# A change to a kernel

A Trainium2 kernel in raw Bass. Each change is traced through the code before it is run; then its result is given, and at the end why.

## The inputs

From the reference program:

~~~python
D_MODEL = 1024
BATCH = 1
SEQ = 1024
DEPTH = 1
CHUNK = 64
Q_BLOCK = 128
PLE_DIM = 256
D_FF = 4 * D_MODEL
EPS = 1e-6
GLA_HEADS = 4
GLA_DK = D_MODEL // 16
GLA_DV = D_MODEL // 8
GLA_GATE_RANK = 16
GLA_TAU = 16.0
GLA_WIDTH = GLA_HEADS * GLA_DV
MLA_HEADS = 8
MLA_NOPE = 64
MLA_ROPE = 32
MLA_V = 64
MLA_QK = MLA_NOPE + MLA_ROPE
MLA_Q_RANK = 256
MLA_KV_RANK = 128
MLA_WIDTH = MLA_HEADS * MLA_V
ROPE_THETA = 10000.0
D_MIX = GLA_WIDTH + MLA_WIDTH
IN_SPLITS = (GLA_HEADS * GLA_DK, GLA_HEADS * GLA_DK, GLA_WIDTH, GLA_GATE_RANK,
             GLA_WIDTH, MLA_Q_RANK, MLA_KV_RANK, MLA_ROPE)
D_IN = (GLA_HEADS * GLA_DK * 2 + GLA_WIDTH * 2 + GLA_GATE_RANK
        + MLA_Q_RANK + MLA_KV_RANK + MLA_ROPE)
POOL_WINDOWS = (2, 4, 8, 16)
N_POOL_GROUPS = len(POOL_WINDOWS)
POOL_WIDTH = D_MODEL // 2
POOL_GC = POOL_WIDTH // N_POOL_GROUPS
HEAD_DIM = 64
N_Q_HEADS = (D_MODEL // 2) // HEAD_DIM
N_KV_HEADS = 2
GROUP = N_Q_HEADS // N_KV_HEADS
WINDOW = 128
BLOCK = 128
def setup_inputs(seed=0):
    out = dict(first_inputs(seed))
    for name, value in second_inputs(seed + 1).items():
        if name != "x":
            out[name + "_2"] = value
    return out
def setup_inputs(seed=0):
    import zlib
    import numpy as np
    out = dict(_drawn_inputs(seed))
    spreads = {}
    factors = {'gla_gate_b': 2.89,
     'mla_q_norm': 6.879,
     'mla_kv_norm': 3.632,
     'qk_norm_q': 6.492,
     'qk_norm_k': 6.408,
     'ple_norm': 14.731,
     'b_ple_gate': 14.937,
     'b_in_2': 4.556,
     'attn_sinks_2': 8.0,
     'gla_gate_w2': 3.274,
     'gla_out_norm': 3.25}
    for name, (base, spread) in spreads.items():
        noise = np.random.default_rng([zlib.crc32(name.encode()), seed]).standard_normal(out[name].shape)
        drawn = base * np.exp(spread * noise) if base else spread * noise
        out[name] = __import__('jax').numpy.asarray(drawn.astype(out[name].dtype))
    for name, factor in factors.items():
        out[name] = (out[name] * factor).astype(out[name].dtype)
    return out
~~~

## The kernel

This version passes the check below. Parts that the changes do not touch are left out, as marked.

~~~python
import math
from contextlib import ExitStack
import concourse.bass as bass
import numpy as np
from concourse import mybir
F32 = mybir.dt.float32
F32R = mybir.dt.float32r
I32 = mybir.dt.int32
ACT = mybir.ActivationFunctionType
ALU = mybir.AluOpType
AX_X = mybir.AxisListType.X
P = 128
S = 1024
D = 1024
DT = D // P
HALF = 512
# ... lines 17 to 21 left out
MH, NOPE, ROPE, QKD = 8, 64, 32, 96
LEVELS = [32, 16, 8, 4, 2, 1]
PIECES = [(qt, c0, min((qt + 1) * P - c0, HALF)) for qt in range(WIN) for c0 in range(0, (qt + 1) * P, HALF)]
PIECES_T = [(half, kt, max(half * HALF, kt * P), (half + 1) * HALF - max(half * HALF, kt * P))
            for half in range(2) for kt in range(4 * half + 4)]
HD, NQ, NKV = 64, 8, 2
# ... lines 28 to 36 stand in the diff
def build(nc, t):
    ctx = ExitStack()
    with ctx:
        base = (nc.sbuf_base + 31) // 32 * 32
        nc.bump_sbuf(int(207.75 * 1024) + base - nc.sbuf_base)
        def at(name, shape, kb, dt=F32):
            return nc.alloc_sbuf_tensor_at(name, shape, dt, offset=base + int(kb * 1024))
        def sem(name):
            return ctx.enter_context(nc.semaphore(name))
        XB, PB, QB_, WB, TB, RB, CB = 0, 32, 96, 160, 184, 192, 204
        X = at("X", [P, DT, S], XB)
        opP_hi, opP_lo = at("opP_hi", [P, DT, S], PB, F32R), at("opP_lo", [P, DT, S], PB + 32, F32R)
        opQ_hi, opQ_lo = at("opQ_hi", [P, DT, S], QB_, F32R), at("opQ_lo", [P, DT, S], QB_ + 32, F32R)
        w_stage = at("w_stage", [P, 2, 1024], WB)
        w_hi, w_lo = at("w_hi", [P, 2, 1024], WB + 8, F32R), at("w_lo", [P, 2, 1024], WB + 16, F32R)
        T = at("T", [P, 2, S], TB)
        R = at("R", [P, S], RB)
        ssq = at("ssq", [P, S], RB + 4)
        sqs = at("sqs", [P, S], RB + 8)
        ones = at("ones", [P, P], CB)
        ident = at("ident", [P, P], CB + 0.5)
        col = at("col", [P, NCOL], CB + 1)
        small = at("small", [P, 64], CB + 1.5)
        eps_c, one_c, halfpi_c = small[:, 0:1], small[:, 1:2], small[:, 2:3]
# ... lines 61 to 63 left out
        Z = at("Z", [P, 16, S], QB_)
# ... lines 65 to 68 left out
        QE = [at("QE0", [P, 2, WIN, 2, CHUNK], QB_ + 40), at("QE1", [P, 2, WIN, 2, CHUNK], PB + 48)]
# ... lines 70 to 110 left out
        vb2 = at("vb2", [P, 2, 2, P], QB_ + 61)
        mask2 = at("mask2", [P, 2, 256], TB)
        qb2 = at("qb2", [P, 2, 4, P], RB + 8)
        wpool = at("wpool", [P, 4, P], RB + 4)
        icnt = at("icnt", [P, 4, 16], CB + 1.75)
# ... lines 116 to 121 stand in the diff
        w_landed = [sem("w_landed0"), sem("w_landed1")]
        w_hi_done, w_lo_done = sem("w_hi_done"), sem("w_lo_done")
        mm_done, evac_done = sem("mm_done"), sem("evac_done")
        operand_hi, operand_ready = sem("operand_hi"), sem("operand_ready")
        sq_done, ssq_done, stat_done, r_done = sem("sq_done"), sem("ssq_done"), sem("stat_done"), sem("r_done")
        x_landed = [sem(f"x_landed{k}") for k in range(DT)]
        x_back = [sem("x_back0"), sem("x_back1")]
        p_landed, cst_landed, ones_set = sem("p_landed"), sem("cst_landed"), sem("ones_set")
        pp_mm, pp_evac, pp_spilled = sem("pp_mm"), sem("pp_evac"), sem("pp_spilled")
        act_step, dve_step, pool_step = sem("act_step"), sem("dve_step"), sem("pool_step")
        relu_sq = sem("relu_sq")
        pp_back, gated, pp_used, x_upd = sem("pp_back"), sem("gated"), sem("pp_used"), sem("x_upd")
        y_stored = sem("y_stored")
        g = {n: sem("gla_" + n) for n in (
            "consts", "w2", "zero", "logit", "lin", "soft", "cum", "exps", "kdec", "ln", "tr", "trc", "upd", "states",
            "lexp", "lq", "lk", "lmm", "lcp", "out", "oraw", "sq", "nst", "rn", "sig", "gated", "normed", "fin")}
        m = {n: sem("mla_" + n) for n in (
            "w0", "w1", "wv", "misc", "consts", "stat", "r", "lat", "angle", "sin", "job", "jev", "sq", "rr", "nrm",
            "swap", "swn", "rope", "scores", "corner", "red", "mx", "st", "exp", "pv", "inv", "ofree", "krot", "ln")}
# ... lines 141 to 147 stand in the diff
            def __init__(self, eng, steps):
                self.eng, self.steps, self.n = eng, steps, 0
            def __call__(self, ins):
                ins.then_inc(self.steps, 1)
                self.n += 1
                self.eng.wait_ge(self.steps, self.n)
        def tile(ap, n):
            return ap[:, n, :] if isinstance(n, int) else ap[:, bass.ds(n, 1), :].rearrange("p a b -> p (a b)")
        def stream(eng, b0, n, body, n0=0, begun=0):
            with eng.Fori(begun, n // 2) as i:
                for j in range(2):
                    body(i * 2 + (b0 + j), i + b0 // 2, i * 2 + (n0 + j), j)
        def started(step):
            def body(b, turn, n, slot):
                return step(b, turn, n, slot, split_next=False)
            return body
        def normed(eng, b0, n, step, n0=0):
            started(step)(b0, b0 // 2, n0, 0)
            step(b0 + 1, b0 // 2, n0 + 1, 1)
            if n > 2:
                stream(eng, b0, n, step, n0, 1)
# ... lines 169 to 178 stand in the diff
            sp.wait_ge(evac_done, B_WOUT)
            def head_weights(h, slot):
                if not isinstance(h, int) or h >= 2:
                    sp.wait_ge(m["job"], h * 12 - 20)
                sp.dma_start(wq_h[:, slot, :], t["w_uq"][bass.ds(h * P, P), :]).then_inc(m[f"w{slot}"], 16)
                sp.dma_start(wk_h[:, slot, :], t["w_uk"][bass.ds(h * P, P), :]).then_inc(m[f"w{slot}"], 16)
            def swap(h, slot):
                sp.wait_ge(m["nrm"], h * 2 + 2)
                if not isinstance(h, int) or h >= 1:
                    sp.wait_ge(m["rope"], h)
                sp.dma_start(SW[64:80, :, :], QK[80:96, slot, :, :]).then_inc(m["swap"], 16)
                sp.dma_start(SW[80:96, :, :], QK[64:80, slot, :, :]).then_inc(m["swap"], 16)
# ... lines 191 to 199 left out
            sp.wait_ge(m["st"], 12 * MH + 1)
            def residual(k, turn, slot):
                if not isinstance(k, int):
                    sp.wait_ge(x_back[slot], turn * 16)
                sp.dma_start(tile(X, k), t["xT"][bass.ds(k * P, P), :]).then_inc(x_back[slot], 16)
            residual(0, 0, 0)
            residual(1, 0, 1)
            with sp.Fori(0, 3) as i:
# ... lines 208 to 218 stand in the diff
            pool.dma_start(col[:, :], t["cols"]).then_inc(cst_landed, 16)
            pool.dma_start(ident[:, :], t["ident"]).then_inc(cst_landed, 16)
            pool.dma_start(p_f[:, :, :], t["pT"].rearrange("(k p) n -> p k n", p=P)).then_inc(p_landed, 16)
            for k in range(DT):
                pool.dma_start(X[:, k, :], t["xT"][k * P:(k + 1) * P, :]).then_inc(x_landed[k], 16)
            pool.memset(ones[:, :], 1.0).then_inc(ones_set, 1)
            pool.memset(eps_c, EPS).then_inc(ones_set, 1)
# ... lines 226 to 229 left out
            pool.wait_ge(ssq_done, 9)
# ... lines 231 to 233 left out
            pool.wait_ge(stat_done, 1)
# ... lines 235 to 288 left out
            for sw, n in ((swq[:, :, :], 4), (swk[:, :].unsqueeze(1), 1)):
                pool.tensor_tensor(sw, sw, bc(tabS[:, :].unsqueeze(1), [P, n, S]), ALU.mult).then_inc(s["swn"], 1)
            pool.wait_ge(s["pool"], 4)
            pool.dma_start(mask2[:, :, :], t["mask2"]).then_inc(s["consts"], 16)
            pool.wait_ge(mm_done, B_WO2)
# ... lines 294 to 313 stand in the diff
            def w_high(b, turn, slot):
                act.wait_ge(w_landed[slot], turn * 16 + 16)
                if not isinstance(b, int) or b >= 2:
                    act.wait_ge(mm_done, b - 1)
                act.activation(w_hi[:, slot, :], w_stage[:, slot, :], ACT.Copy).then_inc(w_hi_done, 1)
            def settle(done=ones_set, value=4):
                act.wait_ge(done, value)
            def next_high(b, turn, slot):
                w_high(b + 1, turn + slot, 1 - slot)
            def square_free(norm, n):
                act.wait_ge(ssq_done, n + (9 * norm + 1))
            def square(src, norm, n, waited=False):
                if not waited:
                    square_free(norm, n)
                act.activation(sqs[:, :], src, ACT.Square).then_inc(sq_done, 1)
            def one(ap, n):
                return ap[:, n:n + 1] if isinstance(n, int) else ap[:, bass.ds(n, 1)]
            def high(hi, src, cbase, n):
                settle()
                act.activation(tile(hi, n), src, ACT.Copy, scale=one(col, n + cbase)).then_inc(operand_hi, 1)
            def inverse_root(norm, users_done):
                if users_done is not None:
                    act.wait_ge(evac_done, users_done)
                act.wait_ge(stat_done, norm + 1)
                link(act.activation(R[:, :], banks(4, 2), ACT.Ln, scale=1.0 / D, bias=eps_c))
                act.activation(R[:, :], R[:, :], ACT.Exp, scale=-0.5).then_inc(r_done, 1)
# ... lines 340 to 414 left out
            def evacuate(h, slot, j):
                bank, half = 6 + j % 2, slice(j % 2 * HALF, (j % 2 + 1) * HALF)
# ... lines 417 to 483 left out
            def mlp(b0, hi, count0, last_group_steps):
                def up(gi):
                    def body(b, turn, n, slot, split_next=True):
                        if split_next:
                            next_high(b, turn, slot)
                        act.wait_ge(relu_sq, gi * 8 + n + (count0 + 1))
                        settle()
                        act.activation(tile(hi, n), T[:, slot, :], ACT.Copy).then_inc(operand_hi, 1)
                    return body
# ... lines 493 to 505 left out
            def down1():
                def body(b, turn, n, slot):
                    next_high(b, turn, slot)
                    act.wait_ge(evac_done, b + 1)
                    square_free(2, n)
                    high(opQ_hi, tile(X, n), C_PLE, n)
                    square(tile(X, n), 2, n, True)
# ... lines 513 to 537 left out
            for gi in range(4):
                act.wait_ge(s["pmm"], gi + 1)
                act.activation(X[:, gi, :], banks(2 * (gi % 2), 2), ACT.Copy,
                               scale=col[:, C_POOLS + gi:C_POOLS + gi + 1]).then_inc(s["y"], 1)
# ... lines 542 to 604 left out
            def merged(i, first):
                for j in range(2):
                    for q in range(3):
# ... lines 608 to 612 left out
                        if q < 2:
                            act.wait_ge(evac_done, i * 6 + (B_MRG + o + 1))
                            settle()
                            act.activation(T[:, q, :], T[:, q, :], ACT.Sigmoid,
                                           bias=one(col, i * 2 + (C_BIN + 10 + 8 * q + j))).then_inc(s["sig"], 1)
            merged(0, True)
            with act.Fori(1, 4) as i:
                merged(i, False)
            for k in range(DT):
                act.wait_ge(s["mrg"], k + 2)
# ... lines 623 to 655 stand in the diff
            def w_low(b, turn, slot):
                v.wait_ge(w_hi_done, b + 1)
                v.tensor_tensor(w_lo[:, slot, :], w_stage[:, slot, :], w_hi[:, slot, :].bitcast(F32), ALU.subtract)\
                 .then_inc(w_lo_done, 1)
            def next_low(b, turn, slot):
                w_low(b + 1, turn, 1 - slot)
            def one(ap, n):
                return ap[:, n:n + 1] if isinstance(n, int) else ap[:, bass.ds(n, 1)]
            def low(hi, lo, src, count, n, cbase=None):
                v.wait_ge(operand_hi, n + (count + 1))
                h = tile(hi, n).bitcast(F32)
                if cbase is None:
                    ins = v.tensor_tensor(tile(lo, n), src, h, ALU.subtract)
                else:
                    ins = v.scalar_tensor_tensor(tile(lo, n), src, one(col, n + cbase), h, ALU.mult, ALU.subtract)
                ins.then_inc(operand_ready, 1)
            def add_square(norm, n):
                v.wait_ge(ssq_done, n + (9 * norm + 1))
                v.wait_ge(sq_done, n + (8 * norm + 1))
                v.tensor_tensor(ssq[:, :], ssq[:, :], sqs[:, :], ALU.add).then_inc(ssq_done, 1)
            def zero_squares(norm):
                if norm:
                    v.wait_ge(stat_done, norm)
                v.memset(ssq[:, :], 0.0).then_inc(ssq_done, 1)
# ... lines 680 to 755 left out
            def factors(lv):
# ... lines 757 to 764 left out
                for par in range(2):
                    r = slice(64 * par, 64 * par + 64)
                    dst = QE[lv % 2][r, :, :, par, :].rearrange("p a w t -> p (a w) t").rearrange("p x (n l) -> p x n l", l=size)
# ... lines 768 to 888 left out
                    v.tensor_tensor(gr, gr, o, ALU.mult).then_inc(g["fin"], 1)
# ... lines 890 to 944 left out
                def up(gi):
                    def body(b, turn, n, slot, split_next=True):
                        if split_next:
                            next_low(b, turn, slot)
                        v.wait_ge(mm_done, b + 1)
                        v.wait_ge(operand_hi, gi * 8 + n + (ready0 - 1))
                        tt = T[:, slot, :]
                        v.tensor_tensor(tt, banks(2 * slot, 2), R[:, :], ALU.mult).then_inc(evac_done, 1)
                        v.wait_ge(evac_done, b + 1)
                        v.scalar_tensor_tensor(tt, tt, 0.0, tt, ALU.max, ALU.mult).then_inc(relu_sq, 1)
                        v.wait_ge(relu_sq, gi * 8 + n + (count0 + 1))
                        v.wait_ge(operand_hi, gi * 8 + n + (ready0 + 1))
                        v.tensor_tensor(tile(lo, n), tt, tile(hi, n).bitcast(F32), ALU.subtract).then_inc(operand_ready, 1)
                    return body
# ... lines 959 to 974 left out
            def acc_down(b, turn, n, slot):
                next_low(b, turn, slot)
                v.wait_ge(mm_done, b + 1)
                v.tensor_tensor(tile(X, n), tile(X, n), banks(2 * slot, 2), ALU.add).then_inc(evac_done, 1)
            def first_down(b, turn, n, slot):
# ... lines 980 to 982 left out
            def down1():
                def body(b, turn, n, slot):
                    acc_down(b, turn, n, slot)
                    v.wait_ge(evac_done, b + 1)
                    low(opQ_hi, opQ_lo, tile(X, n), O_GATE, n, C_PLE)
                    add_square(2, n)
# ... lines 989 to 1015 left out
            def pooled(gi):
# ... lines 1017 to 1019 left out
                src, step, slot = u, 1, 0
                while step < width:
                    dst = T[:, slot, :]
# ... lines 1023 to 1025 left out
                    src, step, slot = dst, step * 2, 1 - slot
# ... lines 1027 to 1085 left out
            def merged(i, first):
                for j in range(2):
                    n = i * 2 + j
                    for q in range(2):
# ... lines 1090 to 1095 left out
                        v.wait_ge(mm_done, b + 1)
                        v.wait_ge(s["mrg"], n + 1)
                        v.tensor_tensor(T[:, q, :], banks(2 * (o % 2), 2), R[:, :], ALU.mult).then_inc(evac_done, 1)
# ... lines 1099 to 1101 left out
                    v.wait_ge(mm_done, b + 1)
                    v.wait_ge(s["sig"], n * 2 + 2)
                    v.tensor_tensor(T[:, 0, :], T[:, 0, :], banks(4, 2), ALU.mult).then_inc(s["ptmp"], 1)
                    v.tensor_tensor(T[:, 1, :], T[:, 1, :], banks(6, 2), ALU.mult).then_inc(s["ptmp"], 1)
                    v.wait_ge(s["ptmp"], n * 2 + 2)
                    v.sem_inc(evac_done, 1)
                    v.tensor_tensor(tile(X, n), T[:, 0, :], T[:, 1, :], ALU.add).then_inc(s["mrg"], 1)
            merged(0, True)
            with v.Fori(1, 4) as i:
                merged(i, False)
# ... lines 1112 to 1157 stand in the diff
                for x, k in enumerate(ks):
                    if ready is not None:
                        pe.wait_ge(operand_ready, ready(k))
                    wh = w_hi[:, wslot, wcols(k if by_tile else x)]
                    wl = w_lo[:, wslot, wcols(k if by_tile else x)]
                    for weight, operand in ((wh, hi), (wh, lo), (wl, hi)):
                        for half in range(2):
                            mm = pe.matmul(ps[:, psum + half, :], weight, operand[:, k, half * HALF:(half + 1) * HALF],
                                           start=(begin and x == 0 and weight is wh and operand is hi),
                                           stop=(end and x == len(ks) - 1 and weight is wl))
                return mm
            def wcols(x):
                return slice(x * P, (x + 1) * P)
            def dense(hi, lo, ready, ks=range(DT)):
                def body(b, turn, n, slot, split_next=True):
                    pe.wait_ge(w_lo_done, b + 1)
                    pe.wait_ge(evac_done, b - 1)
                    product(2 * slot, slot, wcols, hi, lo, ks, ready, True).then_inc(mm_done, 1)
                return body
            def statistic(norm):
                pe.wait_ge(ssq_done, 9 * norm + 9)
                if norm:
                    pe.wait_ge(r_done, norm)
                for half in range(2):
                    mm = pe.matmul(ps[:, 4 + half, :], ones[:, :], ssq[:, half * HALF:(half + 1) * HALF], start=True, stop=True)
                mm.then_inc(stat_done, 1)
# ... lines 1184 to 1254 left out
            def updates(pr):
                for c in range(NCH):
                    toks = slice(64 * (c % 2), 64 * (c % 2) + 64)
                    bank = 4 + 2 * (c % 2) + (c // 2) // 4
# ... lines 1259 to 1280 left out
            def outputs(h):
                pr, r = h // 2, slice(64 * (h % 2), 64 * (h % 2) + 64)
                for w in range(WIN):
                    dst = banks(2 * h, 2)[:, w * P:(w + 1) * P]
# ... lines 1285 to 1345 left out
            def scores_t(h, slot, more, u):
                half, kt, q0, width = PIECES_T[u]
# ... lines 1348 to 1356 left out
            def values(h, slot, u):
                half, kt, q0, width = PIECES_T[u]
# ... lines 1359 to 1392 left out
            def mlp(b0, norm, ahi, alo, a0, hhi, hlo, h0, first):
                up = dense(ahi, alo, lambda k: a0 + k + 1)
                def down(gi):
                    return dense(hhi, hlo, lambda k: gi * 8 + (h0 + k + 1))
                def run(gi, off, step):
                    with pe.Fori(0, 4) as i:
                        for j in range(2):
                            step(gi * 16 + i * 2 + (b0 + off + j), None, None, j)
                first(up)
                run(0, 8, down(0))
                with pe.Fori(1, 4) as gi:
                    run(gi, 0, up)
                    run(gi, 8, down(gi))
# ... lines 1406 to 1464 left out
            with pe.Fori(0, 4) as i:
                for j in range(2):
                    for q in range(2):
                        o = 3 * j + q
                        b = i * 6 + (B_MRG + o)
                        dense(opP_hi, opP_lo, None)(b, None, None, o % 2)
                    o = 3 * j + 2
                    b = i * 6 + (B_MRG + o)
                    pe.wait_ge(w_lo_done, b + 1)
                    pe.wait_ge(s["mrg"], i * 2 + (j + 1))
# ... lines 1475 to 1501 stand in the diff
    def blocks(w):
        k, n = w.shape
        return w.reshape(k // P, P, n // P, P).transpose(2, 1, 0, 3).reshape(n // P * P, k // P * P)
    w_in = f["w_in"][0]
    q, k, v, low, r, cq, ckv, kr = np.split(w_in, np.cumsum([256, 256, 512, 16, 512, 256, 128]), axis=1)
    z = np.zeros((D, 48), np.float32)
    misc = np.concatenate([low, z, kr, z[:, :32]], axis=1)
# ... lines 1509 to 1512 left out
    def mlp(up, down):
        u, out = blocks(up), []
        for gi in range(4):
            out += [u[gi * 1024:(gi + 1) * 1024], blocks(down[gi * 1024:(gi + 1) * 1024])]
        return out
# ... lines 1518 to 1525 left out
    stream = np.concatenate(
# ... lines 1527 to 1546 left out
    for lv, size in enumerate(LEVELS):
        tt = np.concatenate([np.arange(n * 2 * size + size, (n + 1) * 2 * size) for n in range(P // (2 * size))])
# ... lines 1549 to 1584 left out
~~~

## The check

Each version is built for the chip and then run in the instruction-level simulator with its race detector on. The run must end, and the outputs must be finite and agree with the reference within bounds. A version can fail by a data race, a semaphore race, a deadlock, NaN or inf, wrong values, a read of memory that it has not written, or a refusal by the build. The simulator fills memory that was never written with NaN and refuses most reads of bytes that still belong to an earlier tile.

## Change 1, to the kernel above

~~~diff
--- before.py
+++ after.py
@@ -28,9 +28,11 @@
 POOL_W = (2, 4, 8, 16)
 NEG = -1e30
 B_PP, B_WIN, B_WOUT, B_MLP1 = 0, 2, 18, 26
-B_GATE, B_WIN2, B_MRG, B_WO2, B_MLP2, B_END = 90, 98, 108, 132, 140, 204
-O_PP, O_WIN, O_WOUT, O_UP1, O_H1, O_GATE, O_WIN2, O_Y, O_WO2, O_UP2, O_H2 = (
-    0, 2, 10, 18, 26, 58, 66, 74, 82, 90, 98)
+B_GATE, B_WIN2, B_MRG, B_WO2 = 90, 98, 108, 132
+B_WO2B, B_UPA, B_UPB, B_DN0, B_G1, B_DNA, B_DNB, B_END = 140, 148, 156, 164, 172, 212, 220, 228
+STREAM_ROWS = ((26, 140, 0), (140, 156, 8), (156, 220, 16), (220, 228, 24))
+O_PP, O_WIN, O_WOUT, O_UP1, O_H1, O_GATE, O_WIN2, O_Y, O_WO2, O_H2 = (
+    0, 2, 10, 18, 26, 58, 66, 74, 82, 90)
 C_ATTN, C_MLP, C_PLE, C_BPLE, C_MIXPRE, C_MIXPOST, C_MLPPRE, C_MLPPOST = range(0, 64, 8)
 C_BIN, C_POOLS, C_GATEB, C_GOUT, C_QN, C_KVN, C_QKQ, C_QKK, C_SINK = 64, 90, 94, 96, 97, 99, 100, 101, 102
 NCOL = 110
@@ -116,6 +118,10 @@
         m8, e8, d8, r8 = (small[:, 48 + 0:56], small[:, 56:64], small[:, 8:16], small[:, 16:24])
         nm8 = small[:, 24:32]
         Xre = at("Xre", [P, DT, S], PB + 32)
+        mix_sum, mix_sq = at("mix_sum", [P, HALF], RB + 4), at("mix_sq", [P, HALF], RB + 6)
+        res_sum, res_sq = at("res_sum", [P, HALF], RB + 8), at("res_sq", [P, HALF], RB + 10)
+        mix_r = [T[:, 1, HALF:S], T[:, 0, HALF:S]]
+        end_r = [R[:, 0:HALF], R[:, HALF:S]]
         ps = ctx.enter_context(nc.psum_tensor("ps", [P, 8, HALF], F32))
         def banks(a, n):
             return ps[:, a:a + n, :].rearrange("p a b -> p (a b)")
@@ -141,7 +147,11 @@
         s = {n: sem("swa_" + n) for n in (
             "consts", "z", "pool", "ptmp", "pmm", "y", "vtr", "vtc", "zero", "swap", "rope", "swn", "blk", "vb", "qk", "sc", "mx",
             "exp", "den", "tra", "tca", "pv", "on", "otr", "otc", "spill", "sig", "mrg", "mt", "sqsum", "scaled")}
-        fin, normed_out, x2_spilled = [sem("fin0"), sem("fin1")], sem("normed_out"), sem("x2_spilled")
+        x2_spilled, ya_stored = sem("x2_spilled"), sem("ya_stored")
+        n4 = {n: sem("mix_" + n) for n in ("sq", "sum", "stat", "ln", "r", "scaled", "x2")}
+        n5 = {n: sem("res_" + n) for n in ("hi", "ready", "sq", "sum", "stat", "ln", "r")}
+        n6 = {n: sem("end_" + n) for n in ("sq", "sum", "stat", "ln", "r", "normed", "out")}
+        h0 = {n: sem("ffa_" + n) for n in ("relu", "hi", "ready")}
         def bc(ap, shape):
             return ap.to_broadcast(shape)
         class Link:
@@ -169,10 +179,11 @@
         block = ctx.enter_context(nc.Block())
         @block.sync
         def _(sp):
-            def load(b, turn, n, slot):
+            def load(b, turn, n, slot, rows_back=0):
                 if not (isinstance(b, int) and b < 2):
                     sp.wait_ge(w_lo_done, b - 1)
-                sp.dma_start(w_stage[:, slot, :], t["w_stream"][bass.ds(b * P, P), :]).then_inc(w_landed[slot], 16)
+                sp.dma_start(w_stage[:, slot, :], t["w_stream"][bass.ds(b * P - rows_back * P, P), :])\
+                  .then_inc(w_landed[slot], 16)
             load(0, 0, 0, 0)
             load(1, 0, 1, 1)
             stream(sp, 2, B_WOUT, load)
@@ -208,11 +219,13 @@
                 for j in range(2):
                     load(i * 2 + (B_WOUT + 2 + j), None, None, j)
                     residual(i * 2 + (2 + j), i + 1, j)
-            stream(sp, B_WOUT + 8, B_END - B_WOUT - 8, load)
+            for first, end, back in STREAM_ROWS:
+                stream(sp, first, end - first, lambda b, turn, n, slot: load(b, turn, n, slot, back))
             for k in range(DT):
-                sp.wait_ge(fin[k % 2], k // 2 + 1)
-                sp.dma_start(t["out"][k * P:(k + 1) * P, :], X[:, k, :]).then_inc(y_stored, 16)
+                sp.wait_ge(n6["out"], DT + k + 1)
+                sp.dma_start(t["out"][k * P:(k + 1) * P, HALF:S], X[:, k, HALF:S]).then_inc(y_stored, 16)
             sp.wait_ge(y_stored, 16 * DT)
+            sp.wait_ge(ya_stored, 16 * DT)
         @block.gpsimd
         def _(pool):
             link = Link(pool, pool_step)
@@ -294,20 +307,38 @@
             pool.wait_ge(s["spill"], 16)
             for k in range(DT):
                 pool.dma_start(Xre[:, k, :], t["x_spill"][k * P:(k + 1) * P, :]).then_inc(x_landed[k], 16)
-            for k in range(DT):
-                pool.wait_ge(s["scaled"], k + 1)
-                pool.wait_ge(x_landed[k], 32)
-                pool.tensor_tensor(X[:, k, :], X[:, k, :], Xre[:, k, :], ALU.add).then_inc(s["mt"], 1)
-            pool.wait_ge(s["mt"], DT)
-            pool.dma_start(t["x_spill"].rearrange("(k p) n -> p k n", p=P), X[:, :, :]).then_inc(x2_spilled, 16)
-            pool.wait_ge(x2_spilled, 16)
-            pool.wait_ge(mm_done, B_MLP2 + 56)
+            def residual_half(half):
+                c = slice(half * HALF, (half + 1) * HALF)
+                for k in range(DT):
+                    pool.wait_ge(n4["scaled"], half * DT + k + 1)
+                    pool.wait_ge(x_landed[k], 32)
+                    pool.tensor_tensor(X[:, k, c], X[:, k, c], Xre[:, k, c], ALU.add).then_inc(n4["x2"], 1)
+                    if k == 0:
+                        pool.sem_inc(n5["sum"], 1)
+                    if k >= 2:
+                        square_in(half, k - 1)
+                square_in(half, DT - 1)
+            def square_in(half, k):
+                pool.wait_ge(n5["sq"], half * DT + k + 1)
+                pool.wait_ge(n5["sum"], half * DT + k)
+                pool.tensor_tensor(res_sum[:, :], res_sum[:, :], res_sq[:, :], ALU.add).then_inc(n5["sum"], 1)
+            residual_half(0)
+            pool.wait_ge(n4["x2"], DT)
+            pool.dma_start(t["x_spill"].rearrange("(k p) n -> p k n", p=P)[:, :, 0:HALF], X[:, :, 0:HALF]).then_inc(x2_spilled, 16)
+            residual_half(1)
+            pool.wait_ge(n4["x2"], 2 * DT)
+            pool.dma_start(t["x_spill"].rearrange("(k p) n -> p k n", p=P)[:, :, HALF:S], X[:, :, HALF:S]).then_inc(x2_spilled, 16)
+            pool.wait_ge(x2_spilled, 32)
+            pool.wait_ge(mm_done, B_DNA)
             for k in range(DT):
                 pool.dma_start(Xre[:, k, :], t["x_spill"][k * P:(k + 1) * P, :]).then_inc(x_landed[k], 16)
-            for k in range(1, DT, 2):
-                pool.wait_ge(normed_out, k + 1)
+            for k in range(DT):
+                pool.wait_ge(n6["normed"], k + 1)
                 pool.wait_ge(x_landed[k], 48)
-                pool.tensor_tensor(X[:, k, :], X[:, k, :], Xre[:, k, :], ALU.add).then_inc(fin[1], 1)
+                pool.tensor_tensor(X[:, k, 0:HALF], X[:, k, 0:HALF], Xre[:, k, 0:HALF], ALU.add).then_inc(n6["out"], 1)
+                pool.wait_ge(n6["out"], k + 1)
+                pool.dma_start(t["out"][k * P:(k + 1) * P, 0:HALF], X[:, k, 0:HALF]).then_inc(ya_stored, 16)
+            pool.wait_ge(ya_stored, 16 * DT)
         @block.scalar
         def _(act):
             link = Link(act, act_step)
@@ -623,33 +654,94 @@
                 if k == 0:
                     act.wait_ge(mm_done, B_WO2)
                 act.activation(opQ_hi[:, k, :], X[:, k, :], ACT.Copy).then_inc(operand_hi, 1)
-            def wo2_step(b, turn, n, slot):
-                next_high(b, turn, slot)
-                act.wait_ge(evac_done, b + 1)
-                square(tile(X, n), 4, n)
-            act.wait_ge(operand_ready, O_UP2)
-            stream(act, B_WO2, 8, wo2_step)
-            next_high(B_MLP2, B_MLP2 // 2, 0)
-            inverse_root(4, B_MLP2)
-            for k in range(DT):
-                act.wait_ge(s["mt"], k + 1)
-                high(opP_hi, X[:, k, :], C_MLPPRE, k)
+            def half_root(norm, half, bank, dst):
+                act.wait_ge(norm["stat"], half + 1)
+                act.activation(dst, ps[:, bank, :], ACT.Ln, scale=1.0 / D, bias=eps_c).then_inc(norm["ln"], 1)
+                act.wait_ge(norm["ln"], half + 1)
+                act.activation(dst, dst, ACT.Exp, scale=-0.5).then_inc(norm["r"], 1)
+            def cols_of(half):
+                return slice(half * HALF, (half + 1) * HALF)
+            def mix_square(half, n):
+                if n >= 2:
+                    act.wait_ge(n4["sum"], half * DT + n)
+                elif half and n == 0:
+                    act.wait_ge(n4["stat"], 1)
+                act.activation((mix_sq if n else mix_sum)[:, :], X[:, n, cols_of(half)], ACT.Square).then_inc(n4["sq"], 1)
+            def res_high(half, k):
+                act.wait_ge(n4["x2"], half * DT + k + 1)
+                settle()
+                act.activation(opP_hi[:, k, cols_of(half)], X[:, k, cols_of(half)], ACT.Copy,
+                               scale=col[:, C_MLPPRE + k:C_MLPPRE + k + 1]).then_inc(n5["hi"], 1)
                 if k >= 2:
-                    act.wait_ge(s["sqsum"], k - 1)
-                act.activation((sqs if k % 2 == 0 else ssq)[:, :], X[:, k, :], ACT.Square).then_inc(sq_done, 1)
-            act.wait_ge(s["scaled"], DT)
-            inverse_root(5, B_MLP2)
-            def down2():
-                def body(b, turn, n, slot):
-                    next_high(b, turn, slot)
-                    act.wait_ge(evac_done, b + 1)
-                    square(tile(X, n), 6, n)
-                stream(act, B_MLP2 + 56, 6, body)
-                body(B_END - 2, B_END // 2 - 1, 6, 0)
-                act.wait_ge(evac_done, B_END)
-                square(X[:, 7, :], 6, 7)
-            mlp(B_MLP2, opQ_hi, 32, down2)
-            inverse_root(6, B_END)
+                    act.wait_ge(n5["sum"], half * DT + k)
+                elif half and k == 0:
+                    act.wait_ge(n5["stat"], 1)
+                act.activation((res_sq if k else res_sum)[:, :], X[:, k, cols_of(half)], ACT.Square).then_inc(n5["sq"], 1)
+            def ffa_high(half, n, slot):
+                act.wait_ge(h0["relu"], half * DT + n + 1)
+                settle()
+                act.activation(opQ_hi[:, n, cols_of(half)], T[:, slot, cols_of(half)], ACT.Copy).then_inc(h0["hi"], 1)
+            for n in range(DT):
+                next_high(B_WO2 + n, (B_WO2 + n) // 2, n % 2)
+                act.wait_ge(evac_done, B_WO2 + n + 1)
+                mix_square(0, n)
+            for n in range(DT):
+                next_high(B_WO2B + n, (B_WO2B + n) // 2, n % 2)
+                if n == 0:
+                    half_root(n4, 0, 4, mix_r[0])
+                act.wait_ge(evac_done, B_WO2B + n + 1)
+                mix_square(1, n)
+                if n:
+                    res_high(0, n - 1)
+            for n in range(DT):
+                next_high(B_UPA + n, (B_UPA + n) // 2, n % 2)
+                if n == 0:
+                    res_high(0, DT - 1)
+                    half_root(n4, 1, 5, mix_r[1])
+                    half_root(n5, 0, 6, end_r[0])
+                if n:
+                    res_high(1, n - 1)
+                ffa_high(0, n, n % 2)
+            for n in range(DT):
+                next_high(B_UPB + n, (B_UPB + n) // 2, n % 2)
+                if n == 0:
+                    res_high(1, DT - 1)
+                    half_root(n5, 1, 7, end_r[1])
+                ffa_high(1, n, n % 2)
+            def down_split(first):
+                stream(act, first, 8, lambda b, turn, n, slot: next_high(b, turn, slot))
+            def up_split(gi):
+                with act.Fori(0, 4) as i:
+                    for j in range(2):
+                        next_high(gi * 16 + i * 2 + (B_G1 - 16 + j), gi * 8 + i + (B_G1 - 16) // 2, j)
+                        act.wait_ge(relu_sq, gi * 8 + i * 2 + (j + 25))
+                        settle()
+                        act.activation(tile(opQ_hi, i * 2 + j), T[:, j, :], ACT.Copy).then_inc(operand_hi, 1)
+            down_split(B_DN0)
+            with act.Fori(1, 3) as gi:
+                up_split(gi)
+                with act.Fori(0, 4) as i:
+                    for j in range(2):
+                        next_high(gi * 16 + i * 2 + (B_G1 - 8 + j), gi * 8 + i + (B_G1 - 8) // 2, j)
+            up_split(3)
+            def end_square(half, n):
+                if n >= 2:
+                    act.wait_ge(n6["sum"], half * DT + n)
+                elif half and n == 0:
+                    act.wait_ge(n6["stat"], 1)
+                act.activation((mix_sq if n else mix_sum)[:, :], X[:, n, cols_of(half)], ACT.Square).then_inc(n6["sq"], 1)
+            for n in range(DT):
+                next_high(B_DNA + n, (B_DNA + n) // 2, n % 2)
+                act.wait_ge(evac_done, B_DNA + n + 1)
+                end_square(0, n)
+            for n in range(DT):
+                if n < DT - 1:
+                    next_high(B_DNB + n, (B_DNB + n) // 2, n % 2)
+                if n == 0:
+                    half_root(n6, 0, 4, end_r[0])
+                act.wait_ge(evac_done, B_DNB + n + 1)
+                end_square(1, n)
+            half_root(n6, 1, 5, end_r[1])
         @block.vector
         def _(v):
             link = Link(v, dve_step)
@@ -1112,46 +1204,121 @@
             v.wait_ge(s["mrg"], DT + 1)
             for k in range(DT):
                 low(opQ_hi, opQ_lo, X[:, k, :], O_WO2, k)
-            zero_squares(4)
-            def wo2_step(b, turn, n, slot):
-                next_low(b, turn, slot)
+            def cols_of(half):
+                return slice(half * HALF, (half + 1) * HALF)
+            def mix_in(b, half, n):
+                next_low(b, None, n % 2)
                 v.wait_ge(mm_done, b + 1)
-                v.tensor_copy(tile(X, n), banks(2 * slot, 2)).then_inc(evac_done, 1)
-                add_square(4, n)
-            stream(v, B_WO2, 8, wo2_step)
-            next_low(B_MLP2, None, 0)
-            v.wait_ge(r_done, 5)
-            v.wait_ge(evac_done, B_MLP2)
-            v.wait_ge(ssq_done, 45)
-            v.sem_inc(ssq_done, 9)
-            def scaled(k):
-                v.scalar_tensor_tensor(X[:, k, :], X[:, k, :], col[:, C_MIXPOST + k:C_MIXPOST + k + 1], R[:, :],
-                                       ALU.mult, ALU.mult).then_inc(s["scaled"], 1)
-            scaled(0)
-            scaled(1)
+                v.tensor_copy(X[:, n, cols_of(half)], ps[:, 2 * (n % 2) + half, :]).then_inc(evac_done, 1)
+                if n:
+                    v.wait_ge(n4["sq"], half * DT + n + 1)
+                    v.wait_ge(n4["sum"], half * DT + n)
+                    v.tensor_tensor(mix_sum[:, :], mix_sum[:, :], mix_sq[:, :], ALU.add).then_inc(n4["sum"], 1)
+                else:
+                    v.sem_inc(n4["sum"], 1)
+            def scale_mix(half, k):
+                if k == 0:
+                    v.wait_ge(n4["r"], half + 1)
+                v.wait_ge(evac_done, B_WO2 + half * DT + k + 1)
+                v.scalar_tensor_tensor(X[:, k, cols_of(half)], X[:, k, cols_of(half)],
+                                       col[:, C_MIXPOST + k:C_MIXPOST + k + 1], mix_r[half], ALU.mult, ALU.mult)\
+                 .then_inc(n4["scaled"], 1)
+            def res_low(half, k):
+                v.wait_ge(n5["hi"], half * DT + k + 1)
+                v.scalar_tensor_tensor(opP_lo[:, k, cols_of(half)], X[:, k, cols_of(half)],
+                                       col[:, C_MLPPRE + k:C_MLPPRE + k + 1],
+                                       opP_hi[:, k, cols_of(half)].bitcast(F32), ALU.mult, ALU.subtract)\
+                 .then_inc(n5["ready"], 1)
+            def ffa(b, half, n):
+                slot, c = n % 2, cols_of(half)
+                v.wait_ge(mm_done, b + 1)
+                if n >= 2:
+                    v.wait_ge(h0["hi"], half * DT + n - 1)
+                v.tensor_tensor(T[:, slot, c], ps[:, 2 * slot + half, :], end_r[half], ALU.mult).then_inc(evac_done, 1)
+                v.wait_ge(evac_done, b + 1)
+                v.scalar_tensor_tensor(T[:, slot, c], T[:, slot, c], 0.0, T[:, slot, c], ALU.max, ALU.mult)\
+                 .then_inc(h0["relu"], 1)
+                v.wait_ge(h0["hi"], half * DT + n + 1)
+                v.wait_ge(h0["relu"], half * DT + n + 1)
+                v.tensor_tensor(opQ_lo[:, n, c], T[:, slot, c], opQ_hi[:, n, c].bitcast(F32), ALU.subtract)\
+                 .then_inc(h0["ready"], 1)
+            for n in range(DT):
+                mix_in(B_WO2 + n, 0, n)
+            for n in range(DT):
+                mix_in(B_WO2B + n, 1, n)
+                scale_mix(0, n)
+                if n:
+                    res_low(0, n - 1)
+            for n in range(DT):
+                next_low(B_UPA + n, None, n % 2)
+                if n == 0:
+                    res_low(0, DT - 1)
+                    v.wait_ge(n5["r"], 1)
+                scale_mix(1, n)
+                ffa(B_UPA + n, 0, n)
+                if n:
+                    res_low(1, n - 1)
+            for n in range(DT):
+                next_low(B_UPB + n, None, n % 2)
+                if n == 0:
+                    res_low(1, DT - 1)
+                    v.wait_ge(n5["r"], 2)
+                ffa(B_UPB + n, 1, n)
+            v.wait_ge(x2_spilled, 32)
+            stream(v, B_DN0, 8, first_down)
+            def up_rest(gi):
+                with v.Fori(0, 4) as i:
+                    for j in range(2):
+                        b = gi * 16 + i * 2 + (B_G1 - 16 + j)
+                        tt, n = T[:, j, :], i * 2 + j
+                        next_low(b, None, j)
+                        v.wait_ge(mm_done, b + 1)
+                        v.wait_ge(operand_hi, gi * 8 + n + (O_H2 - 9))
+                        v.tensor_tensor(tt, banks(2 * j, 2), R[:, :], ALU.mult).then_inc(evac_done, 1)
+                        v.wait_ge(evac_done, b + 1)
+                        v.scalar_tensor_tensor(tt, tt, 0.0, tt, ALU.max, ALU.mult).then_inc(relu_sq, 1)
+                        v.wait_ge(relu_sq, gi * 8 + n + 25)
+                        v.wait_ge(operand_hi, gi * 8 + n + (O_H2 - 7))
+                        v.tensor_tensor(tile(opQ_lo, n), tt, tile(opQ_hi, n).bitcast(F32), ALU.subtract)\
+                         .then_inc(operand_ready, 1)
+            v.wait_ge(h0["hi"], 2 * DT)
+            with v.Fori(1, 3) as gi:
+                up_rest(gi)
+                with v.Fori(0, 4) as i:
+                    for j in range(2):
+                        acc_down(gi * 16 + i * 2 + (B_G1 - 8 + j), None, i * 2 + j, j)
+            up_rest(3)
+            def end_in(b, half, n):
+                if b < B_END - 1:
+                    next_low(b, None, n % 2)
+                v.wait_ge(mm_done, b + 1)
+                v.tensor_tensor(X[:, n, cols_of(half)], X[:, n, cols_of(half)], ps[:, 2 * (n % 2) + half, :], ALU.add)\
+                 .then_inc(evac_done, 1)
+                if n:
+                    v.wait_ge(n6["sq"], half * DT + n + 1)
+                    v.wait_ge(n6["sum"], half * DT + n)
+                    v.tensor_tensor(mix_sum[:, :], mix_sum[:, :], mix_sq[:, :], ALU.add).then_inc(n6["sum"], 1)
+                else:
+                    v.sem_inc(n6["sum"], 1)
+            def end_scale(half, k):
+                v.wait_ge(evac_done, B_DNA + half * DT + k + 1)
+                v.scalar_tensor_tensor(X[:, k, cols_of(half)], X[:, k, cols_of(half)],
+                                       col[:, C_MLPPOST + k:C_MLPPOST + k + 1], end_r[half], ALU.mult, ALU.mult)\
+                 .then_inc(n6["normed"], 1)
+            for n in range(DT):
+                end_in(B_DNA + n, 0, n)
+            for n in range(DT):
+                end_in(B_DNB + n, 1, n)
+                if n == 0:
+                    v.wait_ge(n6["r"], 1)
+                end_scale(0, n)
+            v.wait_ge(n6["r"], 2)
+            v.wait_ge(n6["out"], DT)
             for k in range(DT):
-                if k + 2 < DT:
-                    scaled(k + 2)
-                low(opP_hi, opP_lo, X[:, k, :], O_UP2, k, C_MLPPRE)
-            def down2():
-                def body(b, turn, n, slot):
-                    acc_down(b, turn, n, slot)
-                    add_square(6, n)
-                stream(v, B_MLP2 + 56, 6, body)
-                body(B_END - 2, B_END // 2 - 1, 6, 0)
-                v.wait_ge(mm_done, B_END)
-                v.tensor_tensor(X[:, 7, :], X[:, 7, :], banks(2, 2), ALU.add).then_inc(evac_done, 1)
-                add_square(6, 7)
-            mlp(B_MLP2, 5, opQ_hi, opQ_lo, 32, O_H2, None, down2)
-            v.wait_ge(r_done, 7)
-            v.wait_ge(evac_done, B_END)
-            for k in range(DT):
-                v.scalar_tensor_tensor(X[:, k, :], X[:, k, :], col[:, C_MLPPOST + k:C_MLPPOST + k + 1], R[:, :],
-                                       ALU.mult, ALU.mult).then_inc(normed_out, 1)
-                if k % 2 == 0:
-                    v.wait_ge(normed_out, k + 1)
-                    v.wait_ge(x_landed[k], 48)
-                    v.tensor_tensor(X[:, k, :], X[:, k, :], Xre[:, k, :], ALU.add).then_inc(fin[0], 1)
+                end_scale(1, k)
+                v.wait_ge(n6["normed"], DT + k + 1)
+                v.wait_ge(x_landed[k], 48)
+                v.tensor_tensor(X[:, k, HALF:S], X[:, k, HALF:S], Xre[:, k, HALF:S], ALU.add).then_inc(n6["out"], 1)
         @block.tensor
         def _(pe):
             def product(psum, wslot, wcols, hi, lo, ks, ready=None, by_tile=False, begin=True, end=True):
@@ -1475,27 +1642,59 @@
                     product(4, o % 2, wcols, opQ_hi, opQ_lo, range(4), lambda k: O_Y + k + 1)
                     product(6, o % 2, lambda x: wcols(x + 4), opQ_hi, opQ_lo, range(4, 8), lambda k: O_Y + k + 1)\
                         .then_inc(mm_done, 1)
-            stream(pe, B_WO2, 8, dense(opQ_hi, opQ_lo, lambda k: O_WO2 + k + 1))
-            statistic(4)
-            def first_up(up):
-                pe.wait_ge(w_lo_done, B_MLP2 + 1)
-                pe.wait_ge(evac_done, B_MLP2)
-                pe.wait_ge(r_done, 5)
+            def half_block(b, slot, half, hi, lo, ready=None, between=None):
+                c = slice(half * HALF, (half + 1) * HALF)
+                pe.wait_ge(w_lo_done, b + 1)
+                pe.wait_ge(evac_done, b - 1)
                 for k in range(DT):
-                    pe.wait_ge(sq_done, 8 * 5 + k + 1)
-                    for half in range(2):
-                        mm = pe.matmul(ps[:, 4 + half, :], ones[:, :],
-                                       (sqs if k % 2 == 0 else ssq)[:, half * HALF:(half + 1) * HALF],
-                                       start=(k == 0), stop=(k == DT - 1))
-                    mm.then_inc(s["sqsum"], 1)
-                    mm = product(0, 0, wcols, opP_hi, opP_lo, (k,), lambda k: O_UP2 + k + 1, True, k == 0, k == DT - 1)
-                pe.wait_ge(s["sqsum"], DT)
-                pe.sem_inc(stat_done, 1)
+                    if ready is not None:
+                        ready(k)
+                    for weight, operand in ((w_hi, hi), (w_hi, lo), (w_lo, hi)):
+                        mm = pe.matmul(ps[:, 2 * slot + half, :], weight[:, slot, wcols(k)], operand[:, k, c],
+                                       start=(k == 0 and weight is w_hi and operand is hi),
+                                       stop=(k == DT - 1 and weight is w_lo))
+                    if between is not None and k == 3:
+                        between()
                 mm.then_inc(mm_done, 1)
-                up(B_MLP2 + 1, None, None, 1)
-                stream(pe, B_MLP2, 8, up, 0, 1)
-            mlp(B_MLP2, 5, opP_hi, opP_lo, O_UP2, opQ_hi, opQ_lo, O_H2, first_up)
-            statistic(6)
+            def half_statistic(norm, half, bank, total):
+                pe.wait_ge(norm["sum"], half * DT + DT)
+                pe.matmul(ps[:, bank, :], ones[:, :], total[:, :], start=True, stop=True).then_inc(norm["stat"], 1)
+            for n in range(DT):
+                half_block(B_WO2 + n, n % 2, 0, opQ_hi, opQ_lo, lambda k: pe.wait_ge(operand_ready, O_WO2 + k + 1))
+            for n in range(DT):
+                half_block(B_WO2B + n, n % 2, 1, opQ_hi, opQ_lo,
+                           between=(lambda: half_statistic(n4, 0, 4, mix_sum)) if n == 0 else None)
+            for n in range(DT):
+                half_block(B_UPA + n, n % 2, 0, opP_hi, opP_lo, lambda k: pe.wait_ge(n5["ready"], k + 1),
+                           (lambda: half_statistic(n4, 1, 5, mix_sum)) if n == 0 else None)
+                if n == 0:
+                    half_statistic(n5, 0, 6, res_sum)
+            half_block(B_UPB, 0, 1, opP_hi, opP_lo, lambda k: pe.wait_ge(n5["ready"], DT + k + 1))
+            half_statistic(n5, 1, 7, res_sum)
+            for n in range(1, DT):
+                half_block(B_UPB + n, n % 2, 1, opP_hi, opP_lo)
+            up2 = dense(opP_hi, opP_lo, None)
+            def h_tiles(gi):
+                return dense(opQ_hi, opQ_lo, lambda k: gi * 8 + (O_H2 - 7 + k))
+            with pe.Fori(0, 4) as i:
+                for j in range(2):
+                    b = i * 2 + (B_DN0 + j)
+                    pe.wait_ge(h0["ready"], 2 * DT)
+                    dense(opQ_hi, opQ_lo, None)(b, None, None, j)
+            with pe.Fori(1, 3) as gi:
+                for off, step in ((0, up2), (8, h_tiles(gi))):
+                    with pe.Fori(0, 4) as i:
+                        for j in range(2):
+                            step(gi * 16 + i * 2 + (B_G1 - 16 + off + j), None, None, j)
+            with pe.Fori(0, 4) as i:
+                for j in range(2):
+                    up2(i * 2 + (B_G1 + 32 + j), None, None, j)
+            for n in range(DT):
+                half_block(B_DNA + n, n % 2, 0, opQ_hi, opQ_lo, lambda k: pe.wait_ge(operand_ready, O_H2 + 17 + k))
+            for n in range(DT):
+                half_block(B_DNB + n, n % 2, 1, opQ_hi, opQ_lo,
+                           between=(lambda: half_statistic(n6, 0, 4, mix_sum)) if n == 0 else None)
+            half_statistic(n6, 1, 5, mix_sum)
 def _layout(i):
     c = np.ascontiguousarray
     f = {k: np.asarray(v) for k, v in i.items()}
~~~

### Trace

1. Hunks in order.
- Constants: block numbers become B_WO2B 140, B_UPA 148, B_UPB 156, B_DN0 164, B_G1 172, B_DNA 212, B_DNB 220, B_END 228. O_UP2 goes, and O_H2 becomes 90.
- Buffers: mix_sum, mix_sq, res_sum, res_sq fill 196–204 KB (the ssq/sqs bytes). mix_r is the upper halves of T. end_r is the halves of R.
- Semaphores: n4, n5, n6, h0, ya_stored arrive. fin and normed_out go.
- SP: row offsets, half output stores.
- Pool: residual, square sums and spill by column halves.
- ACT, DVE, PE: WO2, the first up group and the last down group are split in halves. Statistics use banks 4–7.

2. Weight rows. Is any block fed the wrong row? `bass.ds(b * P - rows_back * P, P)`:
- b 132–139 and 140–147 both read rows 132–139.
- UPA 148–155 and UPB 156–163 both read 140–147.
- DN0 164–171 reads 148–155.
- 172 reads 156, 204 reads 188 (up, group 3).
- DNA 212–219 and DNB 220–227 both read 196–203.

Row 203 was the last row before, so no read runs past the end. All range starts are even, so the slots match.

3. Weight pipeline. ACT `next_high(b, b // 2, n % 2)` prepares b+1 after `mm_done >= b`, so block b-1 is finished. DVE next_low follows w_hi_done. The last calls are at b = 226 on both engines (`if n < DT - 1`, `if b < B_END - 1`), so block 227 is prepared and 228 is never asked for. In the loops, gi=1 gives b = 16+156 = 172 with turn 8+78 = 86; the down half gives 180 with turn 90. Both fit.

4. PSUM. half_block writes bank `2 * slot + half` after `evac_done >= b - 1`.
- Block 132 uses bank 0; block 130, its last user, is evacuated at 131.
- Block 140 uses bank 1, untouched since 130.
- Block 164 writes banks 0 and 1; evac 163 covers block 162 in bank 1.
- Block 165 writes banks 2 and 3; evac 164 covers 163.

Could the statistic placed after k == 3 clear the open group's written-bits? The Trainium skill's PSUM page says a starting matmul clears the bits of its own bank on the quadrants written. The open group is in bank 0 or 1 and the statistic in 4 or 5, so the sum survives.

5. The n4 sum. DVE's `v.sem_inc(n4["sum"], 1)` is not an engine completion. Can it supply count 8 while the n=7 add of half 0 is in flight? The second sem_inc stands behind `v.wait_ge(mm_done, 141)`. Block 140 holds `half_statistic(n4, 0, 4, mix_sum)`, waiting for sum 8, before its last matmul. Eight real counts therefore precede the ninth. n6 has the same shape, with block 220. On ACT, half 1 n=0 waits stat 1 before overwriting mix_sum; n=2 waits sum 10, so mix_sq has been consumed.

6. The n5 sum on Pool. Does the `pool.sem_inc(n5["sum"], 1)` of half 1 race `square_in(0, 7)`? It follows the wait for n4 scaled ≥ 9. DVE issues scale_mix(1, 0) only after `v.wait_ge(n5["r"], 1)`, which needs n5 stat 1, which needs sum 8. This path forces the order too. Half 0 counts sem_inc 1, then squares 1–7 reach 8. Half 1 reaches 16. ACT k=2 waits 2 and 10, matching square_in(half, 1).

7. Xre and opP_lo share bytes 64–96 KB. res_low(0, k) writes columns 0–511 of tile k while Xre's columns 512–1023 are still needed; those are disjoint. For the same columns the chain is Pool add, n4 x2, ACT Copy, n5 hi, DVE write. The reload waits `mm_done >= 212`, so block 211, the last reader of opP_lo, has finished, and x2_spilled 32 counts both stores. No intermediate value of x2_spilled is waited on in the printed lines. Overwriting x_spill comes after all eight x_landed ≥ 32 waits.

8. T and R. mix_r[0] is T[:, 1, 512:]; mix_r[1] is T[:, 0, 512:]. UPA's ffa writes only columns 0–511. UPB's writes 512–1023, after DVE has issued scale_mix(1, 7), the last reader, several completed waits earlier. n ≥ 2 waits `h0["hi"] >= half * DT + n - 1`, freeing the slot. end_r[0] is read after n5 r 1 and end_r[1] after r 2. At the end ACT rewrites R after n6 stat 1, which follows group 3's up reads.

9. Deadlock around UPA n=0. PE block 148 needs n5 ready 1–8, and n4 sum 16 at k=3. DVE has finished mix_in(147) and runs next_low(148) and res_low(0, 7) before waiting n5 r. ACT does res_high(0, 7), then root n4, then root n5. res_high(0, 7) needs sum 7, from the Pool add k=7 and square_in(0, 6), which need scaled 8. All are earlier work, so no cycle forms. A middle trip, n=3 of WO2B: DVE mix_in(143) needs ACT mix_square(1, 3), which precedes res_high(0, 2); that needs scaled 3 from DVE trip 2. Free. UPB n=0: res_high(1, 7) needs x2 16 and sum 15; block 156 then completes, stat 2, r 2. Free.

10. Operand counts. operand_hi and operand_ready stand at 82+8 = 90 after WO2. Group 1 tile 0: DVE waits 8+81 = 89, then 91; PE's h_tiles waits 91; DNA waits 107+k for group 3, and 90+16+1 = 107. relu_sq stands at 32 and the first wait is 8+25 = 33. DN0 waits h0 ready 16. `v.wait_ge(h0["hi"], 2 * DT)` frees T.

11. X before DN0. Could first_down overwrite X while ACT still squares it? DVE passed n5 r 2, hence sum 16, hence all squares. The spill is covered by `v.wait_ge(x2_spilled, 32)`. The body of first_down is left out; it took the same place in the earlier form of the loop as far as the printed lines show.

12. The tail. Pool raises n6 out to 8; DVE waits for 8 before raising 9–16, so SP's waits of 9–16 are met only by DVE. DVE waits normed 8+k+1 and x_landed 48 before adding. The output halves are disjoint; y_stored and ya_stored are awaited at full totals.

13. Removed waits: the operand_ready wait before ACT's squares. ACT now writes mix_sum after evac 133, which DVE reaches after all its low steps, so nothing is exposed. The s["mt"], s["scaled"], r_done and ssq_done waits for norms 4–6 go with their increments. Semaphores listed come to about 151 of the 256 on the core, of which some are reserved. New operands are fp32 or fp32r; Pool touches no PSUM.

14. Weighing. No fault was found. The riskiest access is opP_lo written over Xre half by half, closed by `act.wait_ge(n4["x2"], half * DT + k + 1)` ahead of n5 hi. Remaining doubt sits in left-out lines, such as first_down and any size tied to B_END. The forecast is that the check will be met.

Verdict before the run: it passes the check (chance of passing: 85 in 100).

### Result

The version passed the check.

## Why change 1 passed

A near version failed with a semaphore race:

~~~text
SemaphoreRace: SP (I-447) increments semaphore 136:y_stored from 128 to 144 and is not ordered after Pool (I-11289)'s wait for it >= 128, which can be met by Pool (I-692) (incremented it to 16), Pool (I-697) (incremented it to 32), Pool (I-702) (incremented it to 48), Pool (I-707) (incremented it to 64), Pool (I-712) (incremented it to 80), Pool (I-717) (incremented it to 96), Pool (I-722) (incremented it to 112), Pool (I-727) (incremented it to 128) and also by Pool (I-697) (incremented it to 32), Pool (I-702) (incremented it to 48), Pool (I-707) (incremented it to 64), Pool (I-712) (incremented it to 80), Pool (I-717) (incremented it to 96), Pool (I-722) (incremented it to 112), Pool (I-72 [cut]
~~~

From that version to this one:

~~~diff
--- before.py
+++ after.py
@@ -148,5 +148,5 @@
             "consts", "z", "pool", "ptmp", "pmm", "y", "vtr", "vtc", "zero", "swap", "rope", "swn", "blk", "vb", "qk", "sc", "mx",
             "exp", "den", "tra", "tca", "pv", "on", "otr", "otc", "spill", "sig", "mrg", "mt", "sqsum", "scaled")}
-        x2_spilled = sem("x2_spilled")
+        x2_spilled, ya_stored = sem("x2_spilled"), sem("ya_stored")
         n4 = {n: sem("mix_" + n) for n in ("sq", "sum", "stat", "ln", "r", "scaled", "x2")}
         n5 = {n: sem("res_" + n) for n in ("hi", "ready", "sq", "sum", "stat", "ln", "r")}
@@ -225,5 +225,6 @@
                 sp.wait_ge(n6["out"], DT + k + 1)
                 sp.dma_start(t["out"][k * P:(k + 1) * P, HALF:S], X[:, k, HALF:S]).then_inc(y_stored, 16)
-            sp.wait_ge(y_stored, 16 * 2 * DT)
+            sp.wait_ge(y_stored, 16 * DT)
+            sp.wait_ge(ya_stored, 16 * DT)
         @block.gpsimd
         def _(pool):
@@ -337,5 +338,6 @@
                 pool.tensor_tensor(X[:, k, 0:HALF], X[:, k, 0:HALF], Xre[:, k, 0:HALF], ALU.add).then_inc(n6["out"], 1)
                 pool.wait_ge(n6["out"], k + 1)
-                pool.dma_start(t["out"][k * P:(k + 1) * P, 0:HALF], X[:, k, 0:HALF]).then_inc(y_stored, 16)
+                pool.dma_start(t["out"][k * P:(k + 1) * P, 0:HALF], X[:, k, 0:HALF]).then_inc(ya_stored, 16)
+            pool.wait_ge(ya_stored, 16 * DT)
         @block.scalar
         def _(act):
~~~

The easiest place to break is the last stores. Pool stores columns 0 to 511 of eight tiles and SP stores columns 512 to 1023, and nothing orders those two groups of DMA completions against each other.

The near version put both on `y_stored`. Its message says SP (I-447) raises it from 128 to 144 without being ordered after Pool's wait (I-11289) for 128. That wait can be met by Pool's own eight increments, 16 to 128. The rest of the list is cut; likely it names sets in which an SP increment replaces a Pool one. The printed Pool lines of that version hold no such wait, so it is likely added by the builder or stands in left-out lines.

The rule behind the message: an increment that a wait did not count must be ordered after the wait or after the increments that the wait counted. The DMA page adds that two DMAs in flight sharing a semaphore can fill each other's count.

Here Pool's stores use `.then_inc(ya_stored, 16)` and SP's use `y_stored`. Each reaches 16 × 8 = 128 from one engine and is awaited only at its full total: `sp.wait_ge(y_stored, 16 * DT)`, and `ya_stored` at `16 * DT` on both SP and Pool. The same mixing on `n6["out"]` is stopped by `v.wait_ge(n6["out"], DT)`, ahead of DVE's increments 9 to 16.

The trace in hindsight. Step 12 decided it: it tested which engine meets each count of `n6["out"]` and noted that both store semaphores are awaited at full totals. It did not ask what sharing one store semaphore would do, which is where the near version failed. Steps 5 and 6 closed the same kind of risk for the sums, whose `sem_inc` calls could have mixed with adds in flight.

The recount gives 151 semaphores, 107 for group 3's first tile, 196 to 203 for the last rows.

Step 11 rested on the left-out body of `first_down`. The pass settles, for the simulator, that doubt and the one about sizes tied to B_END. The chip was not run.

To carry over. When a change splits a final store between two issuing engines, one of them Pool, check that each engine's DMA completions have their own semaphore. A full-total wait on a shared one is not enough where another wait takes a partial count, as Pool's wait (I-11289) for 128 did: the near version's only printed wait was `sp.wait_ge(y_stored, 16 * 2 * DT)`, and it still failed.
